# A change to a kernel

A Trainium2 kernel in raw Bass. Each change is traced through the code before it is run; then its result is given, and at the end why.

## The inputs

From the reference program:

~~~python
D_MODEL = 1024
BATCH = 1
SEQ = 512
DEPTH = 1
CHUNK = 64
MAX_STREAM_CHUNKS = 64
POOL_WINDOWS = (2, 4, 8, 16)
POOL_GROUPS = len(POOL_WINDOWS)
D_POOL = D_MODEL // 2
POOL_GW = D_POOL // POOL_GROUPS
D_CONV = D_MODEL // 2
CONV_WIDTH = 31
N_HEADS = 8
QK_NOPE = 64
QK_ROPE = 32
V_HEAD = 64
Q_LORA = 384
KV_LORA = 256
ROPE_THETA = 10000.0
Q_BLOCK = 128
N_BRANCH = 3
OFF_CONV = D_POOL
OFF_Q = OFF_CONV + 2 * D_CONV
OFF_KV = OFF_Q + Q_LORA
OFF_KR = OFF_KV + KV_LORA
OFF_GATE = OFF_KR + QK_ROPE
D_IN = OFF_GATE + N_BRANCH * D_MODEL
IN_SPLITS = (OFF_CONV, OFF_Q, OFF_KV, OFF_KR, OFF_GATE)
N_EXPERTS = 16
N_GROUPS = 4
EXPERTS_PER_GROUP = N_EXPERTS // N_GROUPS
TOPK_GROUPS = 1
TOP_K = 2
D_EXPERT = 512
MOE_BLOCK = 128
D_PLE = 256
DEEPNORM_ALPHA = (2 * DEPTH) ** 0.25
DEEPNORM_BETA = (8 * DEPTH) ** -0.25
LN_EPS = 1e-5
RMS_EPS = 1e-6
DEPTH_2 = 2
N_EVEN = (DEPTH_2 + 1) // 2
N_ODD = DEPTH_2 // 2
ALPHA = (2 * DEPTH_2) ** 0.25
BETA = (8 * DEPTH_2) ** -0.25
def setup_inputs(seed=0):
    out = dict(first_inputs(seed))
    for name, value in second_inputs(seed + 1).items():
        if name != "x":
            out[name + "_2"] = value
    return out
def setup_inputs(seed=0):
    import zlib
    import numpy as np
    out = dict(_drawn_inputs(seed))
    spreads = {}
    factors = {'conv_ln_b': 3.173,
     'q_norm_g': 5.097,
     'kv_norm_g': 4.255,
     'ssm_conv_b_2': 8.0,
     'ssm_d_2': 3.714,
     'ssm_norm_g_2': 8.0,
     'ffn_conv_b_2': 8.0}
    for name, (base, spread) in spreads.items():
        noise = np.random.default_rng([zlib.crc32(name.encode()), seed]).standard_normal(out[name].shape)
        drawn = base * np.exp(spread * noise) if base else spread * noise
        out[name] = jnp.asarray(drawn.astype(out[name].dtype))
    for name, factor in factors.items():
        out[name] = (out[name] * factor).astype(out[name].dtype)
    return out
~~~

## The kernel

This version passes the check below. Parts that the changes do not touch are left out, as marked.

~~~python
from contextlib import ExitStack
import numpy as np
import concourse.bass as bass
from concourse import mybir
F32 = mybir.dt.float32
I32 = mybir.dt.int32
ALU = mybir.AluOpType
ACT = mybir.ActivationFunctionType
AX = mybir.AxisListType
P = 128
S = 512
D = 1024
C8 = D // P
NT = S // P
NS = 4
SLAB = 8
POOL_W = (2, 4, 8, 16)
TAPS = 31
HEADS1, NOPE, ROPE, VH = 8, 64, 32, 64
QL, KVL = 384, 256
EXPERTS, FE, TOPK = 16, 512, 2
# ... lines 22 to 28 left out
FOX_H = 16
FF = 2816
FT = FF // P
NEG = -1e30
# ... lines 33 to 42 stand in the diff
       ("fv", 4), ("fatt", 4 * FOX_H), ("lnm1", 5), ("lnf1", 5)]
def starts(rows, k):
    out, at = {}, 0
    for row in rows:
        out[row[0]] = at
        at += row[k]
    return out, at
SLAB0, NSLABS = starts(STAGES, 1)
T0, _ = starts(STAGES, 2)
A0, _ = starts(AUX, 1)
# ... lines 53 to 68 left out
MIX = dict(ZB=0, ZP=6144, UP=8320, PW=10432, CQ=11488, CKV=13024, KT=14048, KR=15072, COS=15584,
           SIN=16096, QH=16608, KH=20704, V=24800, RT=26848, QB=27872, VB=28896, PTS=29408, SG=30688, MG=16608, GS=27872)
ES = 12
MOE = dict(XG=0, XST=2048, YO=4096, SGB=6144, ACTB=6656, ACTT=7168, PG=7680, XTK=11776, SEL=15872, MT=17920,
           YG=22016, PLE=31712)
SSM = dict(ZS=0, XBC=4096, Y=10240, SUMS=14336, T=18432, BT=18432, XDT=19456, ONE=23568, CB=25616, DT=26640,
           DTV=29712, DTE=30224, ACS=30736, TK=31248)
FFN = dict(G=0, PAD=11264, T=13320, TS=15368, SUMS=26632, E=30728)
FOX = dict(QH=0, KH=8192, V=16384, O=20480, PTS=24576, QB=25856, VB=26880, F=27392, PTS2=31488)
ARENA = 32800
class Count:
    def __init__(self, sem):
        self.sem, self.n, self.i, self.per = sem, 0, None, 0
    def inc(self, ins):
        ins.then_inc(self.sem, 1)
        self.n += 1
    def now(self, back=0):
        return self.n - back if self.i is None else self.i * self.per + (self.n - self.first * self.per - back)
    def enter(self, i, per, first=0):
        self.i, self.per, self.base, self.first = i, per, self.n, first
# ... lines 89 to 95 left out
def build(nc, w_stream, x, p, positions, par, cst, sel16, x_tok, y_slots, out):
    with ExitStack() as ctx:
        def sb(name, cols, dt=F32):
            return ctx.enter_context(nc.sbuf_tensor(name, [P, cols], dt))
        def sem(name):
            return ctx.enter_context(nc.semaphore(name))
        ring = sb("ring", NS * SLAB * P)
        Xt, Rt, SQt = sb("X", C8 * S), sb("R", C8 * S), sb("SQ", C8 * S)
        X, R, SQ = (t[:, :].rearrange("p (c s) -> p c s", s=S) for t in (Xt, Rt, SQt))
        part = sb("part", NPAR)
        cstt = sb("cstt", NCST)
        STD, RSTD = sb("STD", S), sb("RSTD", S)
        stat = sb("stat", 64)
        arena = sb("arena", ARENA)
        bank = [ctx.enter_context(nc.psum_tensor(f"bank{i}", [P, S], F32)) for i in range(8)]
# ... lines 111 to 116 left out
        m_full, a_full = sem("m_full"), sem("a_full")
        m_out = [sem(f"m_out{i}") for i in range(4)]
        a_out = [sem(f"a_out{i}") for i in range(4)]
        constants_loaded, first_loaded, warm = sem("constants_loaded"), sem("first_loaded"), sem("warm")
        x_loaded = [sem(f"x_loaded{n}") for n in range(len(X_PARTS))]
        loaded, p_loaded, sel_loaded = sem("loaded"), sem("p_loaded"), sem("sel_loaded")
        dve_step, act_step = sem("dve_step"), sem("act_step")
        ln_centred, ln_rstd, ln_scaled = sem("ln_centred"), sem("ln_rstd"), sem("ln_scaled")
        ln_squared, ln_done = sem("ln_squared"), sem("ln_done")
        r_centred, r_squared, r_sums, r_mean2, r_var, r_std, r_scaled, x_done = (
            sem(n) for n in ("r_centred", "r_squared", "r_sums", "r_mean2", "r_var", "r_std", "r_scaled", "x_done"))
        conv_in, pads_zero, pool_mixed, rope_q, k_rope, k_rope_in = (
            sem("conv_in"), sem("pads_zero"), sem("pool_mixed"), sem("rope_q"), sem("k_rope"), sem("k_rope_in"))
# ... lines 130 to 135 stand in the diff
            sem(n) for n in ("tok_sum", "y_filled", "gate_done", "r_early", "in_gate"))
        half_summed, half_centred, half_squared, half_squares, half_scaled, half_done = (
            sem(n) for n in ("half_summed", "half_centred", "half_squared", "half_squares", "half_scaled", "half_done"))
        xg_loaded, yo_sent = [sem(f"xg_loaded{n}") for n in range(2)], [sem(f"yo_sent{n}") for n in range(2)]
        yg_loaded = [sem(f"yg_loaded{n}") for n in range(2 * NT)]
        sc_in, sc_y, xbc_conv, xbc_done, dt_e, dt_ln, a_neg, dt_ready = (
            sem(n) for n in ("sc_in", "sc_y", "xbc_conv", "xbc_done", "dt_e", "dt_ln", "a_neg", "dt_ready"))
        ssd_dx, ssd_prev, ssd_l, ssd_e, ssd_m, ssd_d, ssd_u, dte = (
            sem(n) for n in ("ssd_dx", "ssd_prev", "ssd_l", "ssd_e", "ssd_m", "ssd_d", "ssd_u", "dte"))
        ffn_conv, ffn_g, ffn_silu = sem("ffn_conv"), sem("ffn_g"), sem("ffn_silu")
        st_prod, st_copy, st_sum, st_out, st_weights, st_inputs = (
# ... lines 147 to 158 left out
        def ar(at, n, w=S, rows=slice(0, P)):
            return arena[rows, at:at + n * w].rearrange("p (c s) -> p c s", s=w)
        ident, ones, mean_p, mean_d = cm("ident"), cm("ones"), cm("mean_p"), cm("mean_d")
        _m, _o, _s, _x, _f = MIX, MOE, SSM, FOX, FFN
        ZB = ar(_m["ZB"], 12)
        ZP = ar(_m["ZP"], 4, 544)
        UP = ar(_m["UP"], 4, 528)
# ... lines 166 to 168 left out
        RT, MSG, MG = ar(_m["RT"], 2), ar(_m["SG"], 2), ar(_m["MG"], 8)
# ... lines 170 to 222 left out
        H = S // 2
        SUMS = {stage: [arena[:, at:at + 2048].rearrange("p (q n) -> p q n", q=4) for at in ats]
                for stage, ats in (("in", (_m["QH"], _m["QH"] + 2048)), ("gates", (_m["CKV"], _m["KH"])), ("s_in", (_s["SUMS"], _s["SUMS"] + 2048)),
                                   *((n, (_f["SUMS"], _f["SUMS"] + 2048)) for n in ("up0", "down0", "up1", "down1")),
                                   ("fqk", (_x["O"], _x["O"] + 2048)))}
        PROD = {stage: arena[:, at:at + H]
# ... lines 229 to 234 stand in the diff
        GROUPS = (range(0, 4), range(4, 8), range(8, FT // 2))
        TSD = arena[:, _f["TS"]:_f["TS"] + 2 * FT * H].rearrange("p (k s) -> p k s", s=H)
        def quarters(v, e):
            return v.rearrange("p (h e s) -> p h e s", h=2, e=2)[:, :, e]
        def by_quarter(v):
# ... lines 240 to 246 stand in the diff
            for kind, per, each in (("prod", 7, 2), ("copy", 3, 0), ("sum", 2, 0), ("out", 3, 2), ("weights", 1, 0)):
                so_far[kind] += per * (PAIRS[stage] - plain) + each * plain
            so_far["inputs"] += FT // 2 if stage in DOWN else 0 if stage == "gates" else 4
        AFTER = {"in": "uq", "gates": "wout", "s_in": "sout", "up0": "down0", "down0": "down0", "fqk": "fv", "up1": "down1",
                 "down1": "down1"}
        def st_bank(stage, n):
            return bank[(T0[AFTER[stage]] + n) % 4]
        def st_at(kind, stage, p, n, i=None):
            per, each = dict(prod=(7, 2), copy=(3, 0), sum=(2, 0), out=(3, 2), weights=(1, 0))[kind]
            plain = PLAIN[stage]
            base = ST[stage][kind] + each * plain + per * (p - plain) + n
            return base if i is None else i * 2 * per + base
        def st_tile_free(eng, stage, n):
            eng.wait_ge(st_out, st_at("out", stage, PAIRS[stage], -(2, 2, 1, 0)[n]))
        def pair_block(slab, q, k):
            at = ((slab + q // 2) % NS) * SLAB * P + (4 * (q % 2) + k) * P
# ... lines 263 to 282 left out
        total = dict(centred=0, n=0, scaled=0, squared=0)
# ... lines 284 to 300 left out
        HALF = (slice(0, H), slice(H, S))
# ... lines 302 to 312 left out
        def norm_done(name, k=None):
            return NORMS[name]["scaled"] + (NORMS[name]["c"] if k is None else k + 1)
# ... lines 315 to 319 left out
        def pairs(v, j, h):
            return v[:, 2 * j:2 * j + 2, HALF[h]]
        def twice(v):
            return v.rearrange("p (o s) -> p o s", o=1).to_broadcast([P, 2, H])
        def half_sums(h):
# ... lines 325 to 331 stand in the diff
        def a_ready(eng, t, i=None, per=0):
            eng.wait_ge(a_full, lin(i, per, t + 1))
        def m_read(eng, t, i=None, per=0):
            eng.wait_ge(m_out[t % 4], lin(i, per // 4, t // 4 + 1))
        def a_read(eng, t, i=None, per=0):
            eng.wait_ge(a_out[t % 4], lin(i, per // 4, t // 4 + 1))
# ... lines 338 to 349 left out
        def abank(t):
            return bank[4 + t % 4]
        @block.sync
        def _(sp):
# ... lines 354 to 361 left out
            def load(slab, row, i=None, per=0):
                if slab >= NS:
                    sp.wait_ge(slab_used, lin(i, per, slab - NS + 1))
                src = w_stream[row] if isinstance(row, int) else w_stream[bass.ds(row, 1)].rearrange("o p n -> p (o n)")
                sp.dma_start(ring[:, (slab % NS) * SLAB * P:(slab % NS + 1) * SLAB * P], src)\
                    .then_inc(slab_full[slab % NS], 16)
            def run(first, last, back):
                rounds = (last - first) // NS
                with sp.Fori(0, rounds) as i:
                    for slab in range(first, first + NS):
                        load(slab, i * NS + (slab - back), i, NS)
                for slab in range(first + rounds * NS, last):
                    load(slab, slab - back)
            for slab in range(NS):
# ... lines 376 to 382 stand in the diff
            def loads(e, slab0, n, row0, i=None):
                for j in range(n):
                    slab = slab0 + j
                    if slab >= ES:
                        sp.wait_ge(e_used, lin(i, 24, slab - ES + 1))
# ... lines 388 to 411 left out
        def _(pe):
            st = dict(n=0, b=0, pending=False)
            def weights(width=1, i=None, per=0):
                if st["b"] == 0:
                    slab = st["n"]
                    pe.wait_ge(slab_full[slab % NS], lin(i, 16 * per // NS, 16 * (slab // NS + 1)))
                    st["pending"] = slab > 0
                at = ((st["n"] % NS) * SLAB + st["b"]) * P
                st["b"] += width
                if st["b"] == SLAB:
                    st["b"], st["n"] = 0, st["n"] + 1
                return ring[:, at:at + width * P]
            def signal(ins, final=None):
                if final is not None:
                    ins.then_inc(final, 1)
                elif st["pending"]:
                    ins.then_inc(slab_used, 1)
                    st["pending"] = False
# ... lines 430 to 444 left out
            def loop(rounds, tiles, slabs, body):
                n0 = st["n"]
# ... lines 447 to 537 left out
            def four_by_halves(t0, name, between):
                n0 = st["n"]
                for h in range(2):
                    for j in range(4):
# ... lines 542 to 546 left out
                        for k in range(C8):
                            if j == 0:
                                pe.wait_ge(*done(name, h, k))
                            at = ((slab % NS) * SLAB + k) * P
# ... lines 551 to 619 left out
            def products_of(stage, norm, between=None):
# ... lines 621 to 623 left out
                def inputs(k, o, part):
                    if down:
                        return quarters(G[:, 2 * k + o], part)
                    return XE[:, k, o, HALF[part]]
                def sums(q, k):
                    return TSD[:, 4 * k + q] if down else TS[:, q, k]
# ... lines 630 to 671 left out
                def product(p, out, w, v, start, used=0, normed=False, between=None):
                    for n, k in enumerate(chunk_pairs(p)):
                        if normed:
                            pe.wait_ge(*done(norm, 0, 2 * k))
                        if between and n == 3:
                            between()
                        mm = pe.matmul(out, w(n), v(k), start=start and n == 0, stop=n == len(chunk_pairs(p)) - 1,
                                       skip_group_check=not start)
                        if n < used:
                            mm.then_inc(slab_used, 1)
                    mm.then_inc(st_prod, 1)
                def inputs_summed(p, n, first):
                    if down:
                        if p < 3 and n == 1:
# ... lines 686 to 712 stand in the diff
                eight_products()
                if stage in ("s_in", "fqk"):
                    if stage == "s_in":
# ... lines 716 to 742 left out
            _, _, pair_of_inputs = products_of("in", "ln_in")
# ... lines 744 to 765 left out
            def pool_mixes():
                for g in range(4):
# ... lines 768 to 770 left out
                    pe.matmul(abank(t)[:, :], pmat("pool_w", g, P), UP[:, g, 16:16 + S], start=True, stop=True)\
                        .then_inc(a_full, 1)
            pe.wait_ge(k_rope, HEADS1)
# ... lines 774 to 796 stand in the diff
                t = A0["route"]
                if q == 0:
                    a_read(pe, t - 4)
                for k in range(C8):
                    if q in (0, 2):
                        pe.wait_ge(*done("ln1", q // 2, k))
# ... lines 803 to 844 left out
            def wide(t, lhs, slab0, i=None):
                if t >= 4:
                    em_read(pe, t - 4, i)
                for k, w_ in enumerate(lhs):
# ... lines 849 to 851 left out
                    at = (slab % ES) * SLAB * P + (k % 2) * S
# ... lines 853 to 916 left out
            def ple_half(h, between={}):
                n0 = st["n"]
                for j, (gate, m) in enumerate(PLE_HALF[h]):
# ... lines 920 to 925 left out
                    for k, v in enumerate(chunks):
                        at = ((slab % NS) * SLAB + block + k) * P
# ... lines 928 to 964 left out
                        st_tile_free(pe, "s_in", n)
# ... lines 966 to 1068 left out
            def ffn(layer, before, after):
                seven_products(f"up{layer}", before, {(0, C8 - 1): lambda: r_stats(before, 1)})
                stage = f"down{layer}"
                _, _, pair = products_of(stage, None)
# ... lines 1073 to 1084 left out
                        st_tile_free(pe, "fqk", q)
# ... lines 1086 to 1116 left out
        def _(act):
# ... lines 1118 to 1191 left out
            def attention(name, early):
# ... lines 1193 to 1203 left out
                def transposed(h, n, i=None):
                    t, at, w = transposed_tile(name, h, n), (0, 512, 896)[n], (512, 384, 384)[n]
# ... lines 1206 to 1250 left out
            half_deviation("ln_in", 1)
            half_scale_and_shift("ln_in", 1)
            act.wait_ge(rope_q, 1)
# ... lines 1254 to 1269 stand in the diff
                act.wait_ge(st_prod, st_at("prod", stage, p, 4, i))
                if free1:
                    act.wait_ge(*free1)
                of1, of2 = (dict(bias=b_) if b_ is not None else {} for b_ in (bias1, bias2))
                act.activation(first[:, 0:H], a, fn, **of1).then_inc(st_out, 1)
                act.wait_ge(st_prod, st_at("prod", stage, p, 6, i))
                act.activation(first[:, H:S], b, fn, **of1).then_inc(st_out, 1)
# ... lines 1277 to 1321 left out
            def latent_values():
# ... lines 1323 to 1326 left out
                for g in range(4):
                    t = A0["poolw"] + g
                    a_ready(act, t)
                    act.activation(ZB[:, g], abank(t)[:, :], ACT.Identity, bias=cm("zero", 1),
                                   scale=pc("pool_scale", g)).then_inc(a_out[t % 4], 1)
                act.wait_ge(*done("ln_in", 1, C8 - 1))
                spare = NB - LEAST
                act.dma_start(y_slots[LEAST:NB].rearrange("b p (c s) -> p b c s", s=S),
                              X[:, 0:2].rearrange("p (o c) s -> p o c s", o=1).to_broadcast([P, spare, 2, S]))\
                    .then_inc(y_filled, 16)
# ... lines 1337 to 1354 stand in the diff
            a_ready(act, t)
            act.activation(AFF[:, 0:64], abank(t)[:, 0:64], ACT.Sigmoid).then_inc(a_out[t % 4], 1)
            for q in range(NT):
                for half in range(2):
                    t = A0["xtok1"] + 2 * q + half
                    a_ready(act, t)
                    act.activation(XTK[:, q, half * S:(half + 1) * S], abank(t)[:, :], ACT.Copy)\
                        .then_inc(a_out[t % 4], 1)
# ... lines 1363 to 1508 left out
            def ffn(layer, after):
# ... lines 1510 to 1514 left out
                def pair(p, i):
                    copies(stage, p, i)
                    silu(p, i)
                    n = 2 * (p % 2)
                    outputs(stage, p, FP[:, n, 2:2 + S], FP[:, n + 1, 2:2 + S], i,
                            (ffn_conv, lin(i, 4, 48 * layer + 2 * p + 1)), (ffn_conv, lin(i, 4, 48 * layer + 2 * p + 2)))
# ... lines 1521 to 1550 left out
            for p in range(2, C8):
# ... lines 1552 to 1558 left out
                a_, _, b_, c_ = (st_bank("fqk", n)[:, 0:H] for n in range(4))
# ... lines 1560 to 1582 left out
        def _(dve):
            step = Count(dve_step)
            def sync():
                dve.wait_ge(dve_step, step.now())
            def norm_dve(name, between=None):
                n = NORMS[name]
                t = A0[name]
                if n["ln"]:
                    a_ready(dve, t)
                    for k in range(n["c"]):
                        ins = dve.scalar_tensor_tensor(out=n["src"][:, k], in0=abank(t)[:, :],
# ... lines 1594 to 1653 left out
            def sums_of_weights(stage, p, i=None):
                first, each = STAGE_SLABS[stage]
                slab = first + each * p
                def blocks(q, n=1):
                    at = ((slab + q // 2) % NS) * SLAB * P + (q % 2) * S
                    return ring[:, at:at + n * S]
                for n in (slab, slab + 1):
                    dve.wait_ge(slab_full[n % NS], lin(i, 16, 16 * (n // NS + 1)))
                s = SUMS[stage][p % 2]
                step.inc(dve.tensor_tensor(s[:, 0:2], blocks(2, 2).rearrange("p (q n) -> p q n", q=2),
                                           blocks(0).rearrange("p (q n) -> p q n", q=1).to_broadcast([P, 2, S]),
                                           ALU.subtract))
                sync()
                step.inc(dve.tensor_tensor(s[:, 2], s[:, 1], blocks(2), ALU.add))
                sync()
                dve.tensor_tensor(s[:, 3], blocks(1), s[:, 2], ALU.subtract).then_inc(st_weights, 1)
# ... lines 1670 to 2003 left out
            def pool_mix(g):
# ... lines 2005 to 2011 left out
                lo = 0
# ... lines 2013 to 2036 left out
                dve.scalar_tensor_tensor(out=RT[:, 0], in0=mbank(t)[:, :], scalar=ATT["att"]["scale"], in1=COS,
                                         op0=ALU.mult, op1=ALU.mult).then_inc(m_out[t % 4], 1)
                m_ready(dve, t + 1)
                dve.scalar_tensor_tensor(out=RT[:, 1], in0=mbank(t + 1)[:, :], scalar=ATT["att"]["scale"], in1=SIN,
                                         op0=ALU.mult, op1=ALU.mult).then_inc(m_out[(t + 1) % 4], 1)
# ... lines 2042 to 2049 left out
            attention("att")
            def merge(n):
                p, m, t = n // 2, n % C8, proj_tile(n)
                g = GS[:, 2 * (p % 2) + n % 2]
                a_ready(dve, t)
# ... lines 2055 to 2087 stand in the diff
            merge(23)
            sync()
            dve.engine_nop().then_inc(merged, 1)
            dve.wait_ge(y_filled, 16)
            residual_norm("ln1")
# ... lines 2093 to 2157 left out
            for q in range(NT):
                c = slice(16 * q, 16 * q + 16)
                ins = dve.scalar_tensor_tensor(out=DEST[:, c], in0=BSTART, scalar=float(P), in1=abank(t)[:, c],
# ... lines 2161 to 2206 left out
            def x_evacuate(b, i=None):
                for n in range(3):
# ... lines 2209 to 2211 left out
                    at = C8 * (b % 2) + 3 * n
                    dve.tensor_copy(XST[:, at:at + w], abank(t)[:, 0:w * P].rearrange("p (k s) -> p k s", s=P))\
                        .then_inc(e_aout[t % 4], 1)
            def product(b, i=None):
                t = gate_tile(b) + 1
                em_read(dve, t - 1, i)
                em_ready(dve, t, i)
                if b:
                    ea_ready(dve, actt_tile(b - 1), i)
                dve.tensor_tensor(ACTB, ebank(t)[:, :], SGB, ALU.mult).then_inc(e_mout[t % 4], 1)
# ... lines 2222 to 2242 left out
            def ple(m, h=0):
# ... lines 2244 to 2357 left out
                tiles_ready("s_in", m)
# ... lines 2359 to 2380 left out
                tiles_ready("s_in", 8 + m)
# ... lines 2382 to 2386 left out
                tiles_ready("s_in", 12 + q)
# ... lines 2388 to 2466 left out
            def ffn(layer, after):
# ... lines 2468 to 2480 left out
                    def w(j):
                        return column(i, 6, PAR0[f"ffn_conv{layer}"] + 3 * c + j)
# ... lines 2483 to 2496 left out
                def pair(p, i, last=False):
                    third_sum(stage, p, i)
                    if last:
                        sums_of_weights(f"down{layer}", 0)
                    else:
                        sums_of_weights(stage, p + 1, i)
                    fourth_output(stage, p, FP[:, 2 * (p % 2) + 1, 2 + H:2 + S], i)
                    gate(p, i)
                    if p % 2 == 0:
                        sums_of_gates(p // 2 - 1, i)
                    conv(p, 0, i)
                    conv(p, 1, i)
# ... lines 2509 to 2545 left out
            for p in range(2, C8):
# ... lines 2547 to 2550 left out
                for h in range(2):
                    r = slice(64 * h, 64 * h + 64)
                    ins = dve.tensor_tensor(QK[0:64, 4 * p + 2 + h, HALF[1]], st_bank("fqk", 3)[r, 0:H], PROD["fqk"][r],
# ... lines 2554 to 2570 left out
        def _(pool):
            def attention(name, values_there):
# ... lines 2573 to 2579 left out
                def columns(h, i=None):
                    if h >= 2 or i is not None:
                        a_ready(pool, values_tile(name, h - 2, 1), i, 8)
                    at = h * 64 if i is None else None
# ... lines 2584 to 2603 left out
                pool.tensor_copy(ATT["att"]["KH"][64:96, h], KR[64:96, :]).then_inc(k_rope, 1)
# ... lines 2605 to 2666 left out
def _blocks(w, cols):
    k = w.shape[0] // P
    return [w[i * P:(i + 1) * P, c:c + P] for c in cols for i in range(k)]
def _tiles(w, a=0, b=None):
    return _blocks(w, range(a, w.shape[1] if b is None else b, P))
def _wide(w, width):
# ... lines 2673 to 2681 stand in the diff
def _stream(a):
    w_in = a["w_in"][0]
    off = np.cumsum([0, 512, 512, 512, QL, KVL, ROPE])
    kr = w_in[:, off[5]:off[6]]
    krs = np.concatenate([kr[:, 16:], kr[:, :16]], 1)
# ... lines 2687 to 2694 left out
    uq = a["w_uq"][0].reshape(QL, HEADS1, NOPE + ROPE)
    b += _tiles(uq[:, :, :NOPE].reshape(QL, -1))
    for r in range(2):
        rope = uq[:, 4 * r:4 * r + 4, NOPE:]
# ... lines 2699 to 2708 stand in the diff
    b += _tiles(a["ple_proj"][0], 0, 4 * P) + _tiles(a["ple_gate"][0], 6 * P) + _tiles(a["ple_proj"][0], 4 * P)
    s = a["sc_ssm_w_in_2"][0]
    for m in range(C8):
        b += _pair(s, D + m * P, 2 * D + m * P)
    for at in (0, 4 * D, 3 * D):
# ... lines 2714 to 2733 left out
    b += ffn(0)
    fox = a["fox_w_in_2"][0]
    for m in range(0, 16, 2):
# ... lines 2737 to 2743 stand in the diff
        out[n // SLAB, :, n % SLAB] = x
    return out.reshape(rows, P, SLAB * P)
def _params(a):
    part = np.zeros((P, NPAR), np.float32)
# ... lines 2748 to 2775 left out
    def rows(w):
# ... lines 2777 to 2829 left out
~~~

## The check

Each version is built for the chip and then run in the instruction-level simulator with its race detector on. The run must end, and the outputs must be finite and agree with the reference within bounds. A version can fail by a data race, a semaphore race, a deadlock, NaN or inf, wrong values, a read of memory that it has not written, or a refusal by the build. The simulator fills memory that was never written with NaN and refuses most reads of bytes that still belong to an earlier tile.

## Change 1, to the kernel above

~~~diff
--- before.py
+++ after.py
@@ -33,10 +33,10 @@
 TWO_PI = 2.0 * np.pi
 MAGIC = 1.5 * 2.0 ** 23
 STAGES = [("in", 19, 5), ("uq", 3, 8), ("uk", 1, 4), ("uv", 1, 0), ("att", 0, 4 * HEADS1),
-          ("branch", 36, 0), ("wout", 12, 12), ("pg", 6, 6), ("ple", 4, 16),
+          ("branch", 24, 0), ("wout", 12, 12), ("pg", 6, 6), ("ple", 4, 16),
           ("s_in", 44, 0), ("sout", 20, 16), ("up0", 44, 0), ("down0", 34, 8), ("fqk", 16, 0), ("fv", 8, 4),
           ("fatt", 0, 4 * FOX_H), ("fout", 12, 12), ("up1", 44, 0), ("down1", 34, 8)]
-AUX = [("ln_in_0", 2), ("ln_in_1", 2), ("qrms", 1), ("kvrms", 1), ("uv", 4), ("poolw", 4), ("att", 4 * HEADS1), ("proj", 14), ("convln", 4), ("proj2", 8), ("ln1", 5),
+AUX = [("ln_in_0", 2), ("ln_in_1", 2), ("qrms", 1), ("kvrms", 1), ("uv", 4), ("poolw", 4), ("att", 4 * HEADS1), ("convln", 4), ("proj", 2), ("ln1", 5),
        ("route", 1), ("xtok1", 8), ("count", 1), ("slots", 1), ("mout0", 4), ("ln2_0", 2), ("mout1", 4), ("ln2_1", 2),
        ("dt", 1), ("acst", 1), ("btok", 2), ("xtok", 8), ("cb", 2),
        ("state", 6), ("head", 25), ("grms1", 1), ("lnm0", 5), ("lnf0", 5), ("f", 1),
@@ -130,6 +130,9 @@
         att_q, att_v, att_masked, att_max, att_rs, att_prob = (
             sem(n) for n in ("att_q", "att_v", "att_masked", "att_max", "att_rs", "att_prob"))
         merged = sem("merged")
+        b_full = [sem(f"b_full{n}") for n in range(2)]
+        b_prod, b_copy, b_sum, b_out, b_weights, b_inputs = (
+            sem(n) for n in ("b_prod", "b_copy", "b_sum", "b_out", "b_weights", "b_inputs"))
         routed, xtok_sent, slots_known, experts_known, slots_split, table_known = (
             sem(n) for n in ("routed", "xtok_sent", "slots_known", "experts_known", "slots_split", "table_known"))
         tok_sum, y_filled, gate_done, r_early, in_gate = (
@@ -229,6 +232,17 @@
                 for stage, at in (("in", _m["QB"]), ("gates", _m["COS"]), ("s_in", _s["CB"]), ("up0", _f["E"]), ("down0", _f["E"]),
                                   ("fqk", _x["PTS"]), ("up1", _f["E"]), ("down1", _f["E"]))}
         GS = ar(_m["GS"], 4)
+        BW = [arena[:, _m["V"] + n * 1024:_m["V"] + (n + 1) * 1024] for n in range(2)]
+        BS = [R[:, 2 * n:2 * n + 2].rearrange("p o (q c) -> p (o q) c", q=2) for n in range(2)]
+        BT_ = [ar(_m["UP"] + n * 2048, 4).rearrange("p q (k s) -> p q k s", k=2) for n in range(2)]
+        BPROD = arena[:, _m["UP"] + 4096:_m["UP"] + 4096 + S // 2]
+        BPLAIN = (7, 11)
+        def branch_number(p):
+            return p if p < 7 else p - 1
+        def branch_inputs(p):
+            return ZB[:, 4 * (p // 4):4 * (p // 4) + 4].rearrange("p (k o) s -> p k o s", o=2)
+        def branch_block(p, q, k):
+            return BW[p % 2][:, (2 * q + k) * P:(2 * q + k + 1) * P]
         TS = SQt[:, :].rearrange("p (q k s) -> p q k s", q=4, k=4)
         XE = Xt[:, :].rearrange("p (k o s) -> p k o s", o=2, s=S)
         DOWN = ("down0", "down1")
@@ -240,7 +254,7 @@
             return v.rearrange("p (h s) -> p h s", h=2)
         PLAIN = {"in": 0, "gates": 0, "s_in": 2, "up0": 2, "down0": 0, "fqk": 2, "up1": 2, "down1": 0}
         PAIRS = {"in": 7, "gates": 12, "s_in": 22, "up0": 22, "down0": 6, "fqk": 8, "up1": 22, "down1": 6}
-        STAGE_SLABS = {"in": (SLAB0["in"] + 5, 2), "gates": (SLAB0["branch"], 3), **{n: (SLAB0[n], 2) for n in ("s_in", "up0", "down0", "fqk", "up1", "down1")}}
+        STAGE_SLABS = {"in": (SLAB0["in"] + 5, 2), "gates": (SLAB0["branch"], 2), **{n: (SLAB0[n], 2) for n in ("s_in", "up0", "down0", "fqk", "up1", "down1")}}
         ST, so_far = {}, dict(prod=0, copy=0, sum=0, out=0, weights=0, inputs=0)
         for stage, plain in PLAIN.items():
             ST[stage] = dict(so_far)
@@ -325,7 +339,7 @@
             return pairs(SQ, 1, 1 - h)
         LN = {"ln_in": dict(index=0, src=X), "ln2": dict(index=1, src=R)}
         def proj_tile(n):
-            return A0["proj"] + n if n < 14 else A0["convln"] + n - 13 if n < 16 else A0["proj2"] + n - 16
+            return A0["convln"] + n - 13 if n < 16 else A0["proj"] + n - 22
         block = ctx.enter_context(nc.Block())
         def m_ready(eng, t, i=None, per=0):
             eng.wait_ge(m_full, lin(i, per, t + 1))
@@ -376,7 +390,19 @@
                 load(slab, slab)
             sp.dma_start(PLE, p.rearrange("(c p) s -> p c s", p=P)).then_inc(p_loaded, 16)
             m0 = SLAB0["ple"]
-            run(NS, m0, 0)
+            n0 = SLAB0["branch"]
+            run(NS, n0 + 4, 0)
+            sp.wait_ge(a_full, A0["att"] + 4 * HEADS1)
+            for r in range(12):
+                if r - 2 in BPLAIN:
+                    sp.wait_ge(a_full, proj_tile(2 * (r - 2) + 1) + 1)
+                elif r >= 2:
+                    sp.wait_ge(b_prod, 7 * branch_number(r - 2) + 7)
+                sp.dma_start(BW[r % 2], w_stream[NSLABS + 12 * EXPERTS + r]).then_inc(b_full[r % 2], 16)
+                if r + 2 < 12:
+                    load(n0 + 2 * r + 4, n0 + 2 * r + 4)
+                    load(n0 + 2 * r + 5, n0 + 2 * r + 5)
+            run(n0 + 24, m0, 0)
             def expert(b, i=None, k=0):
                 col = BEI[0:1, b:b + 1] if i is None else BEI[0:1, bass.ds(i * 2 + k, 1)]
                 return sp.value_load(col, min_val=0, max_val=EXPERTS - 1)
@@ -686,27 +712,35 @@
                             pe.wait_ge(st_inputs, t0 + GROUPS[p].stop)
                     elif first and stage != "gates":
                         pe.wait_ge(st_inputs, t0 + n)
-                def pair(p, i, first=False, begun=False):
+                def pair(p, i, first=False, begun=False, behind=None):
                     slab = n0 + each * p
+                    behind = behind or (lambda q: None)
                     def total(q, n):
                         return SUMS[stage][p % 2][:, q, n * P:(n + 1) * P]
                     if not begun:
                         begin(p, i, first)
+                    behind(1)
                     pe.wait_ge(st_weights, st_at("weights", stage, p, 1, i))
                     inputs_summed(p, 1, first)
                     product(p, e, lambda n: total(1, n), lambda k: sums(0, k), True)
+                    behind(2)
                     pe.wait_ge(st_copy, st_at("copy", stage, p, 1, i))
                     inputs_summed(p, 2, first)
                     product(p, b, lambda n: total(2, n), lambda k: sums(1, k), False)
+                    behind(3)
                     product(p, a, lambda n: pair_block(slab, 1, n), lambda k: inputs(k, 1, 0), False)
+                    behind(4)
                     pe.wait_ge(st_copy, st_at("copy", stage, p, 3, i))
                     inputs_summed(p, 3, first)
                     product(p, c, lambda n: total(0, n), lambda k: sums(2, k), False, 1)
+                    behind(5)
                     pe.wait_ge(st_sum, st_at("sum", stage, p, 1, i))
                     product(p, b, lambda n: total(3, n), lambda k: inputs(k, 1, 1), False)
+                    behind(6)
                     pe.wait_ge(st_sum, st_at("sum", stage, p, 2, i))
                     inputs_summed(p, 4, first)
                     product(p, c, lambda n: pair_block(slab, 3, n), lambda k: sums(3, k), False)
+                    behind(7)
                 return eight_products, begin, pair
             def seven_products(stage, norm, between):
                 eight_products, begin, pair = products_of(stage, norm, between)
@@ -774,23 +808,75 @@
             eight_gates, begin_gates, pair_of_gates = products_of("gates", "ln_in")
             attention("att", latent_values, pool_mixes, lambda: begin_gates(0, None, True))
             def projection(n):
-                t = proj_tile(n)
+                p, t = n // 2, proj_tile(n)
                 a_read(pe, t - 4)
+                pe.wait_ge(b_out, 4 * branch_number(p - 1) + 3 + n % 2 if p == 11 else 4 * branch_number(p))
+                if n % 2 == 0:
+                    pe.wait_ge(b_full[p % 2], 16 * (p // 2 + 1))
                 for k in range(4):
-                    if n == 16:
-                        pe.wait_ge(ln_done, norm_done("convln", k))
-                    mm = pe.matmul(abank(t)[:, :], weights(1), ZB[:, 4 * (n // 8) + k], start=(k == 0), stop=(k == 3))
-                    signal(mm, a_full if k == 3 else None)
+                    w = branch_block(p, ((2, 1), (0, 3))[n % 2][k % 2], k // 2)
+                    mm = pe.matmul(abank(t)[:, :], w, branch_inputs(p)[:, k // 2, k % 2], start=(k == 0), stop=(k == 3))
+                mm.then_inc(a_full, 1)
             def projections(p):
                 projection(2 * p)
                 projection(2 * p + 1)
+            def branch_product(p, q):
+                j, v = branch_number(p), branch_inputs(p)
+                a, e, b, c = (bank[4 + n][:, 0:H] for n in range(4))
+                def product(out, w, x, start):
+                    for k in range(2):
+                        mm = pe.matmul(out, w(k), x(k), start=start and k == 0, stop=k == 1, skip_group_check=not start)
+                    mm.then_inc(b_prod, 1)
+                def total(q_):
+                    return lambda k: BS[p % 2][:, q_, k * P:(k + 1) * P]
+                def sums(q_):
+                    return lambda k: BT_[p // 4 % 2][:, q_, k]
+                def blocks(q_):
+                    return lambda k: branch_block(p, q_, k)
+                def inputs(o, part):
+                    return lambda k: v[:, k, o, HALF[part]]
+                if q == 1:
+                    if p == 0:
+                        for n in range(4):
+                            a_read(pe, A0["att"] + 4 * HEADS1 - 4 + n)
+                        for out in (b, c):
+                            pe.matmul(out, ident, cstt[:, 0:H], start=True, stop=True)
+                    else:
+                        pe.wait_ge(b_out, 4 * j - 3)
+                    if p == 8:
+                        for n in range(4):
+                            a_read(pe, A0["convln"] + n)
+                        pe.wait_ge(ln_done, norm_done("convln", 3))
+                    pe.wait_ge(b_full[p % 2], 16 * (p // 2 + 1))
+                    product(a, blocks(2), inputs(0, 0), True)
+                elif q == 2:
+                    if j:
+                        pe.wait_ge(b_copy, 3 * j - 1)
+                    pe.wait_ge(b_weights, j + 1)
+                    pe.wait_ge(b_inputs, p // 4 + 1)
+                    product(e, total(1), sums(0), True)
+                elif q == 3:
+                    pe.wait_ge(b_copy, 3 * j + 1)
+                    product(b, total(2), sums(1), False)
+                elif q == 4:
+                    product(a, blocks(1), inputs(1, 0), False)
+                elif q == 5:
+                    pe.wait_ge(b_copy, 3 * j + 3)
+                    product(c, total(0), sums(2), False)
+                elif q == 6:
+                    pe.wait_ge(b_sum, 2 * j + 1)
+                    product(b, total(3), inputs(1, 1), False)
+                else:
+                    pe.wait_ge(b_sum, 2 * j + 2)
+                    product(c, blocks(3), sums(3), False)
             for p in range(12):
-                pair_of_gates(p, None, p == 0, p == 0)
+                pair_of_gates(p, None, p == 0, p == 0,
+                              None if p in (0, 8) else lambda q: branch_product(p - 1, q))
                 st["n"] += 2
                 if p == 7:
+                    pe.wait_ge(b_out, 4 * branch_number(6) + 3)
                     stats("convln", [(merged, 1)], lambda: projections(7))
-                else:
-                    projections(p)
+            projections(11)
             pe.wait_ge(merged, 2)
             out_tiles("ln1", [MG[:, k] for k in range(C8)], "gates", late=(merged, 3))
             def route(q):
@@ -1254,16 +1340,22 @@
             act.activation(SIN, RT[:, 0], ACT.Sin, bias=cm("zero", 1)).then_inc(act_step, 1)
             act.activation(COS, RT[:, 1], ACT.Sin, bias=cm("zero", 1)).then_inc(act_step, 1)
             step.n = 2
-            def copies(stage, p, i=None):
+            def copies(stage, p, i=None, behind=None):
                 a, e, b, c = (st_bank(stage, n)[:, 0:H] for n in range(4))
                 act.wait_ge(st_prod, st_at("prod", stage, p, 1, i))
                 act.activation(b, a, ACT.Copy).then_inc(st_copy, 1)
+                if behind:
+                    behind(1)
                 act.wait_ge(st_prod, st_at("prod", stage, p, 2, i))
                 act.activation(PROD[stage], e, ACT.Copy).then_inc(st_copy, 1)
+                if behind:
+                    behind(2)
                 act.wait_ge(st_prod, st_at("prod", stage, p, 3, i))
                 if stage in DOWN:
                     act.wait_ge(st_out, st_at("out", stage, p, 0))
                 act.activation(c, b, ACT.Copy).then_inc(st_copy, 1)
+                if behind:
+                    behind(3)
             def outputs(stage, p, first, second, i=None, free1=None, free2=None, fn=ACT.Copy,
                         bias1=None, bias2=None, fn2=None):
                 a, e, b, c = (st_bank(stage, n)[:, 0:H] for n in range(4))
@@ -1337,18 +1429,37 @@
             attention("att", latent_values)
             def gate_outputs(p):
                 if p >= 2:
-                    for n in range(2):
-                        a_read(act, proj_tile(2 * p - 4 + n))
+                    if p - 2 in BPLAIN:
+                        for n in range(2):
+                            a_read(act, proj_tile(2 * p - 4 + n))
+                    else:
+                        act.wait_ge(b_out, 4 * branch_number(p - 2) + 4)
                 g, bias = 2 * (p % 2), [pc("b_gate", 2 * p + n) for n in range(2)]
                 outputs("gates", p, GS[:, g], GS[:, g + 1], fn=ACT.Sigmoid, bias1=bias[0], bias2=bias[1])
                 act.wait_ge(st_sum, st_at("sum", "gates", p, 2))
                 act.activation(GS[:, g + 1, H:S], GS[:, g + 1, H:S], ACT.Sigmoid, bias=bias[1]).then_inc(gate_done, 1)
+            def branch_copy(p, q):
+                j = branch_number(p)
+                a, e, b, c = (bank[4 + n][:, 0:H] for n in range(4))
+                act.wait_ge(b_prod, 7 * j + q)
+                if q == 1:
+                    if j:
+                        act.wait_ge(b_out, 4 * j - 1)
+                    act.activation(b, a, ACT.Copy).then_inc(b_copy, 1)
+                elif q == 2:
+                    if j:
+                        act.wait_ge(b_sum, 2 * j)
+                    act.activation(BPROD, e, ACT.Copy).then_inc(b_copy, 1)
+                else:
+                    if j:
+                        act.wait_ge(b_out, 4 * j)
+                    act.activation(c, b, ACT.Copy).then_inc(b_copy, 1)
             for p in range(12):
                 if p == 8:
                     squares("convln")
                     normalise("convln", lambda: copies("gates", 8))
                 else:
-                    copies("gates", p)
+                    copies("gates", p, None, None if p == 0 else lambda q: branch_copy(p - 1, q))
                 gate_outputs(p)
             residual_norm("ln1")
             t = A0["route"]
@@ -2055,33 +2166,97 @@
                 dve.wait_ge(st_out, st_at("out", "gates", p, 2 + n % 2))
                 if n % 2:
                     dve.wait_ge(gate_done, p + 1)
-                if n:
+                if n % 2:
                     a_read(dve, proj_tile(n - 1))
                 sync()
-                if n < C8:
-                    dve.tensor_tensor(MG[:, m], abank(t)[:, :], g, ALU.mult).then_inc(a_out[t % 4], 1)
-                else:
-                    dve.tensor_tensor(RT[:, m % 2], abank(t)[:, :], g, ALU.mult).then_inc(a_out[t % 4], 1)
-                    a_read(dve, t)
-                    step.inc(dve.tensor_tensor(MG[:, m], MG[:, m], RT[:, m % 2], ALU.add))
+                dve.tensor_tensor(RT[:, m % 2], abank(t)[:, :], g, ALU.mult).then_inc(a_out[t % 4], 1)
+                a_read(dve, t)
+                step.inc(dve.tensor_tensor(MG[:, m], MG[:, m], RT[:, m % 2], ALU.add))
+            def sums_of_branch(p):
+                def blocks(q, n=1):
+                    return BW[p % 2][:, 2 * P * q:2 * P * (q + n)]
+                dve.wait_ge(b_full[p % 2], 16 * (p // 2 + 1))
+                s = BS[p % 2]
+                step.inc(dve.tensor_tensor(s[:, 0:2], blocks(2, 2).rearrange("p (q n) -> p q n", q=2),
+                                           blocks(0).rearrange("p (q n) -> p q n", q=1).to_broadcast([P, 2, H]),
+                                           ALU.subtract))
+                sync()
+                step.inc(dve.tensor_tensor(s[:, 2], s[:, 1], blocks(2), ALU.add))
+                sync()
+                dve.tensor_tensor(s[:, 3], blocks(1), s[:, 2], ALU.subtract).then_inc(b_weights, 1)
+            def sums_of_branch_inputs(g):
+                v, t = branch_inputs(4 * g), BT_[g % 2]
+                lo, hi = v[:, :, :, 0:H], v[:, :, :, H:S]
+                step.inc(dve.tensor_tensor(t[:, 0], lo[:, :, 0], hi[:, :, 0], ALU.subtract))
+                step.inc(dve.scalar_tensor_tensor(out=t[:, 2], in0=hi[:, :, 0], scalar=-1.0, in1=hi[:, :, 1],
+                                                  op0=ALU.mult, op1=ALU.subtract))
+                sync()
+                step.inc(dve.tensor_tensor(t[:, 1], hi[:, :, 1], t[:, 0], ALU.subtract))
+                sync()
+                dve.tensor_tensor(t[:, 3], lo[:, :, 1], t[:, 1], ALU.subtract).then_inc(b_inputs, 1)
+            def branch_places(p):
+                m, g = 2 * p % C8, 2 * (p % 2)
+                return GS[:, g], GS[:, g + 1], *((MG[:, m], MG[:, m + 1]) if p < 4 else (RT[:, 0], RT[:, 1]))
+            def branch_third_sum(p):
+                j, b = branch_number(p), bank[6][:, 0:H]
+                dve.wait_ge(b_copy, 3 * j + 3)
+                dve.tensor_tensor(b, b, BPROD, ALU.add).then_inc(b_sum, 1)
+            def branch_first_output(p):
+                j, (g1, _, o1, _) = branch_number(p), branch_places(p)
+                dve.wait_ge(st_out, st_at("out", "gates", p, 3))
+                dve.wait_ge(gate_done, p + 1)
+                sync()
+                dve.wait_ge(b_prod, 7 * j + 4)
+                dve.tensor_tensor(o1[:, 0:H], bank[4][:, 0:H], g1[:, 0:H], ALU.mult).then_inc(b_out, 1)
+            def branch_fourth_output(p):
+                j, (_, g2, _, o2) = branch_number(p), branch_places(p)
+                dve.wait_ge(b_prod, 7 * j + 5)
+                dve.tensor_tensor(o2[:, H:S], bank[7][:, 0:H], BPROD, ALU.add).then_inc(b_sum, 1)
+                dve.wait_ge(b_sum, 2 * j + 2)
+                dve.tensor_tensor(o2[:, H:S], o2[:, H:S], g2[:, H:S], ALU.mult).then_inc(b_out, 1)
+            def branch_last_outputs(p):
+                j, (g1, g2, o1, o2), m = branch_number(p), branch_places(p), 2 * p % C8
+                dve.wait_ge(b_prod, 7 * j + 6)
+                dve.tensor_tensor(o1[:, H:S], bank[6][:, 0:H], g1[:, H:S], ALU.mult).then_inc(b_out, 1)
+                dve.wait_ge(b_prod, 7 * j + 7)
+                dve.tensor_tensor(o2[:, 0:H], bank[7][:, 0:H], g2[:, 0:H], ALU.mult).then_inc(b_out, 1)
+                if p >= 4:
+                    dve.wait_ge(b_out, 4 * j + 4)
+                    step.inc(dve.tensor_tensor(MG[:, m:m + 2], MG[:, m:m + 2], RT, ALU.add))
             sums_of_weights("gates", 0)
             for p in range(12):
-                if p and p != 8:
-                    merge(2 * p - 2)
-                    merge(2 * p - 1)
+                branch = p not in (0, 8)
                 if p < 7:
                     conv_taps(68 + 8 * p, 72 + 8 * p)
+                if p == 0:
+                    for n in range(4):
+                        a_read(dve, A0["att"] + 4 * HEADS1 - 4 + n)
+                    sums_of_branch_inputs(0)
+                if p < 11:
+                    sums_of_weights("gates", p + 1)
                 third_sum("gates", p)
+                if branch:
+                    branch_third_sum(p - 1)
+                    branch_first_output(p - 1)
+                if p not in BPLAIN:
+                    sums_of_branch(p)
                 fourth_output("gates", p, GS[:, 2 * (p % 2) + 1, H:S])
+                if branch:
+                    branch_fourth_output(p - 1)
                 if p < 7:
                     conv_taps(72 + 8 * p, 76 + 8 * p)
+                if p == 2:
+                    sums_of_branch_inputs(1)
                 if p == 6:
                     sync()
                     dve.engine_nop().then_inc(merged, 1)
-                if p < 11:
-                    sums_of_weights("gates", p + 1)
+                if branch:
+                    branch_last_outputs(p - 1)
                 if p == 7:
                     norm_dve("convln", lambda: (merge(14), merge(15)))
+                if p == 8:
+                    dve.wait_ge(ln_done, norm_done("convln", 3))
+                    sums_of_branch_inputs(2)
             merge(22)
             sync()
             dve.engine_nop().then_inc(merged, 1)
@@ -2673,9 +2848,9 @@
     k = w.shape[0] // P
     return [w[i * P:(i + 1) * P, c + j:c + j + P]
             for c in range(0, w.shape[1], width) for i in range(k) for j in range(0, width, P)]
-def _pair(w, col1, col2):
+def _pair(w, col1, col2, padded=True):
     u, g = _blocks(w, [col1]), _blocks(w, [col2])
-    none = [np.zeros((P, P), np.float32)] * (4 - len(u) // 2)
+    none = [np.zeros((P, P), np.float32)] * (4 - len(u) // 2) if padded else []
     return g[0::2] + none + u[1::2] + none + u[0::2] + none + g[1::2] + none
 def _last_again(blocks):
     return blocks + blocks[len(blocks) // 2:]
@@ -2699,10 +2874,12 @@
         b += _tiles(rope.reshape(QL, -1)) + _tiles(np.concatenate([rope[..., 16:], rope[..., :16]], -1).reshape(QL, -1))
     ukv = a["w_ukv"][0].reshape(KVL, HEADS1, NOPE + VH)
     b += _tiles(ukv[:, :, :NOPE].reshape(KVL, -1)) + _wide(ukv[:, :, NOPE:].reshape(KVL, -1), 512)
+    branches = []
     for g, name in ((0, "pool_proj"), (2, "mla_proj"), (1, "conv_proj")):
         at = off[6] + g * D
         for m in range(0, C8, 2):
-            b += _pair(w_in, at + m * P, at + (m + 1) * P) + _blocks(a[name][0], [m * P, (m + 1) * P])
+            b += _pair(w_in, at + m * P, at + (m + 1) * P)
+            branches += _pair(a[name][0], m * P, (m + 1) * P, False)
     b += _last_again(_tiles(a["w_out"][0])) + _tiles(a["ple_gate"][0], 0, 6 * P)
     for e in range(EXPERTS):
         b += _wide(a["exp_w_up"][0, e], FE) + _wide(a["exp_w_down"][0, e], 512)
@@ -2737,7 +2914,8 @@
         b += _pair(fox, m * P, (m + 1) * P)
     b += _wide(fox[:, 2 * D:3 * D], 512) + _last_again(_tiles(a["fox_w_out_2"][0]))
     b += ffn(1)
-    rows = NSLABS + 12 * EXPERTS
+    b += branches
+    rows = NSLABS + 12 * EXPERTS + 12
     assert len(b) == rows * SLAB, (len(b), rows * SLAB)
     out = np.empty((rows, P, SLAB, P), np.float32)
     for n, x in enumerate(b):
~~~

### Trace

1. The hunks, in order.
   - `STAGES`/`AUX`: "branch" goes from 36 slabs to 24. "proj" (14) and "proj2" (8) become one "proj" of 2 after "convln".
   - Semaphores: `b_full[2]`, `b_prod`, `b_copy`, `b_sum`, `b_out`, `b_weights`, `b_inputs`.
   - Buffers: `BW` on V, `BS` on R[0:4], `BT_` and `BPROD` from UP.
   - `STAGE_SLABS["gates"]` steps by 2; `proj_tile` is renumbered.
   - SP: loads 12 branch rows, interleaved with gate slabs.
   - PE: `pair` gains `behind`; `projection` reads `BW`; `branch_product` uses banks 4 to 7.
   - ACT: `copies` gains `behind`; `branch_copy` is new; `gate_outputs` waits on `b_out`.
   - DVE: weight sums, input sums, third sum and four outputs per branch; `sums_of_weights` moves earlier.
   - Host: `_pair(..., False)` and 12 rows at the end of the stream.

2. Space. `BW` is 24800..26848, and RT starts at 26848. `BT_` is 8320..10368 and 10368..12416; `BPROD` is 12416..12672, below CKV at 13024, where `SUMS["gates"][0]` lies. UP, PW, CQ and V must be dead by then. SP waits `a_full` at `A0["att"] + 32` before the first `BW` row, and DVE waits the last four attention tiles' `a_out` before the first input sums. Whether the omitted convolution code uses R or PW cannot be seen.

3. Weights layout. `_pair(w, c1, c2, False)` on 512 rows gives g even, u odd, u even, g odd: 8 blocks, one row. `branch_block(p, q, k)` has q=2 as u even and q=1 as u odd. `projection` takes ((2,1),(0,3))[n%2][k%2] with k//2, against input chunk 2*(k//2)+k%2 = k. The values match.

4. Sums. `BS` is [P,4,256]; the subtraction operands are [P,2,256]. `BT_` is [P,4,2,256], and `lo[:, :, 0]` is [P,2,256]. Every dependent pair has a `sync()` between. The final ops raise `b_weights` and `b_inputs`. Branch numbers run 0..6 for p=0..6 and 7..9 for p=8..10, so `b_inputs` values 1, 2, 3 are raised at p=0, 2, 8 and wanted by branches 0, 4, 8.

5. SP and slots. Can the reordering deadlock? At r=p-1 SP loads the slabs of gate pair p+1; the second needs pair p-1's second slab, freed as PE moves into pair p (the freeing line in `begin` is left out). PE reaches that point without DVE's iteration p. `BW[r%2]` waits `b_prod` of branch r-2, or for r=9 `a_full` past `proj_tile(15)`. No cycle appears. Slab arithmetic: n0=24, `run(4,28)` makes 6 rounds; `run(48,66)` makes 4 and a rest of 2.

6. `sums_of_weights("gates", p+1)` now precedes `third_sum(p)`. Does it overwrite sums that pair p-1 still reads? From p=2 on, `branch_last_outputs(p-2)` waited `b_prod` 7j+7, issued after all of pair p-1. At p=1, slab n0+5 must be loaded, which needs pair 0's second slab released after product 7. Closed by those waits.

7. One branch, j in general.
   - Product 1 waits `b_out` 4j-3 (bank 4 read). Product 2 waits `b_copy` 3j-1 (bank 5 read).
   - ACT's copy into bank 6 waits `b_out` 4j-1; its copy into bank 7 waits `b_out` 4j.
   - DVE's order of `b_out` is: bank 4 gives 4j+1, the bank 7 fourth output 4j+2, bank 6 gives 4j+3, the last bank 7 read 4j+4.
   - Products 6 and 7 wait `b_sum` 2j+1 and 2j+2.

   So bank 6 is free at 4j+3, but bank 7 only at 4j+4. For branches 0 to 6, accumulation with `start=False` in banks 6 and 7 finds written bits set by the identity matmuls at p=0.

8. Tile numbers. The sum before convln is 2+2+1+1+4+4+32 = 46. Tiles 46, 47, 48, 49 lie in banks 6, 7, 4, 5, since `abank(t)` is `bank[4 + t % 4]`. Proj tiles 50, 51 lie in banks 6, 7; ln1 starts at 52, still a multiple of 4. `proj_tile(14)` = 46+1 = 47, bank 7; `proj_tile(15)` = 48, bank 4.

9. The two plain pairs. For p=11, `projection` waits `4 * branch_number(10) + 3 + n % 2`: 39 before tile 50 (bank 6), 40 before tile 51 (bank 7). That matches step 7.

   For p=7 the loop waits `4 * branch_number(6) + 3` = 27, which frees bank 6 for the mean tile 46. Then `projection(14)` waits `4 * branch_number(p)`. `branch_number(7)` is 7-1 = 6, so the wait is 24, weaker than the 27 already passed. Branch 6's last read of bank 7, `dve.tensor_tensor(o2[:, 0:H], bank[7][:, 0:H], ...)`, raises `b_out` to 28. Nothing seen here waits for 28 before the matmul into bank 7.

10. Does another wait order it?
   - `a_read(pe, 43)` concerns an attention tile.
   - `b_full[1]` at 64 is row 7, loaded after `b_prod` 42 only.
   - `(merged, 1)` is raised in DVE's iteration 6, before branch 6's outputs.
   - DVE's `b_prod` 49 orders product 7 before the read, not the read before the next write.

   The body of `stats` is left out. A wait on squares before the callback would order it through `norm_dve`. But tiles 47 and 48 precede the variance tile 49, and DVE merges 14 and 15 inside its norm, which points to the callback running between the mean and the squares.

11. What the overlap does. PE overwrites columns 0:512 of bank 7 while DVE may read columns 0:256 for `o2`. The Trainium skill's PSUM page says that a TensorE write and a VectorE access to one bank and quadrant are not arbitrated and raise a collision. The four mean matmuls make a real overlap improbable, yet elapsed work is not an ordering.

12. Remaining places. `gate_outputs(9)` reads `a_out` for tiles 47 and 48, and the others from p=2 on wait `b_out` 4j+4. Branch 8 waits all convln tiles and `ln_done`. RT reuse is covered by `sync()` in `branch_first_output`. `merge(22)` and `merge(23)` follow branch 10's outputs. These hold.

13. Weighing. The arithmetic, the layout and the deadlock check hold. The one open access is tile 47 in bank 7 against branch 6's last read, guarded at 24 or 27 where 28 is needed. The forecast is a data race on that PSUM bank. The doubt is the unseen `stats` body.

Verdict before the run: it fails with a data race (chance of passing: 27 in 100).

### Result

The version failed with a data race.

~~~text
PsumBankConflict: PSUM bank conflict (core 0): DVE READ(bank7) and the earlier PE WRITE(bank7) both use PSUM bank 7, partitions 0-31, and nothing orders them: the earlier instruction is PE instruction #843 and engine DVE is only synchronized with PE instructions through #835.
Prior Instruction I-2323 :  PE Matmult out=[dt.float32@bank7_set:[[512, 128], [1, 512]]] in=[dt.float32@arena_set+3584:[[32800, 128], [1, 512]], dt.float32@arena_set+26208:[[32800, 128], [1, 128]]] start_tensor_calc=False stop_tensor_calc=True tile_size=(128, 128) tile_position=(0, 0)  update:S[a_full]++1
Current Instruction I-10424 : DVE TensorTensor wait:S[b_prod]>=49 out=[dt.float32@arena_set+27360:[[32800, 128], [1, 256]]] in=[dt.float32@bank7_set:[[512, 128], [1, 256]], dt.float32@arena_set+28384:[[32800, 128], [1, 256]]] op=AluOpType.mult  update:S[b_out]++1
~~~

## Trying a fix

Step 9 of the trace found this fault. PE #843, adding ZB chunk 7 into bank7, is the last matmul of `projection(14)`, tile 47; I-10424, waiting `b_prod` 49, is branch 6's last bank 7 read. PE needs `b_out` 28; its waits give 24 and 27.

~~~diff
--- before.py
+++ after.py
@@ -811,5 +811,5 @@
                 p, t = n // 2, proj_tile(n)
                 a_read(pe, t - 4)
-                pe.wait_ge(b_out, 4 * branch_number(p - 1) + 3 + n % 2 if p == 11 else 4 * branch_number(p))
+                pe.wait_ge(b_out, 4 * branch_number(p - 1) + 3 + n % 2 if p == 11 else 4 * branch_number(p) + 4)
                 if n % 2 == 0:
                     pe.wait_ge(b_full[p % 2], 16 * (p // 2 + 1))
~~~

Only pairs 7 and 11 call `projection`, so the changed arm asks for 28, which is raised after the read. DVE reaches it in `branch_last_outputs(6)`, before its convln norm, and `b_prod` 49 precedes `stats` on PE, so no cycle appears. The mean tile keeps its wait for 27. The remaining risk is a second fault in left-out norm code, such as a use of R beside `BS` in iteration 8. Chance of passing: 77 in 100.

The patched version passed the check.

The run confirms that waiting for 28 orders tile 47 after the bank 7 read, and no further fault showed; nothing was run on a chip. The patch cures the fault, since the read itself raises that count. It gives up only the overlap of `projection(14)` with that read. Tile 48, in bank 4, needs 25 but already stands behind tile 47, and pair 11 keeps 39 and 40.

## Why change 1 failed

The deciding rule is the checker's: two engines on one PSUM bank and partitions must be ordered. The Trainium skill's PSUM page agrees that a TensorE write and a VectorE read of one bank and quadrant collide. Before the change every projection tile was read under `a_out`, so `a_read(pe, t - 4)` covered its bank. A chip is exposed to that error, or to a read of already overwritten sums, if the timing falls so; not run.

The trace in hindsight. Step 9 decided it; steps 8 and 10 placed tile 47 in bank 7 and eliminated other waits.

Step 6 is false in "From p=2 on, `branch_last_outputs(p-2)` waited". At p=9 that would be branch 7, which is plain and has no such call, since iteration 8 sets `branch` false. There, as at p=1, the cover is the slab load: slabs 44 and 45 replace pair 8's 40 and 41, and the freeing line of the second is left out.

Step 10 rested on the left-out `stats` body. The message settles that doubt: nothing there orders the write. The patched version's run reported no fault in the places that steps 2, 5 and 6 left open.

To carry over. When a counter numbers only some iterations and the skipped ones use the same buffers, such as PSUM banks, compute the wait at each skipped index and compare it with the count raised by the last read of that very buffer.
